# A change to a kernel

A Trainium2 kernel in Tile. Each change is traced through the code before it is run; then its result is given, and at the end why.

## The reference

~~~python
import numpy as np
def setup_inputs():
    batch, seq_len, in_dim, out_dim = 16, 2048, 256, 256
    rank = 16
    return {
        "x": np.random.randn(batch, seq_len, in_dim).astype(np.float32),
        "W": np.random.randn(in_dim, out_dim).astype(np.float32) * 0.02,
        "lora_A": np.random.randn(in_dim, rank).astype(np.float32) * 0.02,
        "lora_B": np.random.randn(rank, out_dim).astype(np.float32) * 0.02,
        "lora_E": np.random.randn(rank).astype(np.float32),
        "scale": np.float32(1.0),
    }
def reference(x: np.ndarray, W: np.ndarray, lora_A: np.ndarray, lora_B: np.ndarray,
              lora_E: np.ndarray, scale: float) -> np.ndarray:
    batch, seq_len, in_dim = x.shape
    out_dim = W.shape[1]
    x_flat = x.reshape(-1, in_dim)
    y = x_flat @ W
    lora_out = x_flat @ lora_A
    lora_out = lora_out * lora_E
    lora_out = lora_out @ lora_B
    y = y + scale * lora_out
    return y.reshape(batch, seq_len, out_dim).astype(np.float32)
import numpy as _np_drawn
_drawn = setup_inputs
def setup_inputs():
    _np_drawn.random.seed(8457646)
    return _drawn()
~~~

## The kernel

This version passes the check below.

~~~python
from contextlib import ExitStack
import concourse.bass as bass
import concourse.tile as tile
from concourse import bass_utils, mybir
from concourse.masks import make_identity
from concourse._compat import with_exitstack
PLAN = [16] + [32] * 7 + [16]
ROWS, SLOTS = 32, 6
LEAD = 6
AFTER = {2: [6, 7, 8]}
CG = 2
@with_exitstack
def kernel_body(
    ctx: ExitStack,
    tc: tile.TileContext,
    x: bass.AP,
    W: bass.AP,
    lora_A: bass.AP,
    lora_B: bass.AP,
    lora_E: bass.AP,
    scale: bass.AP,
    out: bass.AP,
):
    nc = tc.nc
    P = 128
    FP32 = mybir.dt.float32
    BF16 = mybir.dt.bfloat16
    x_flat = x.flatten_outer_dims()
    out_flat = out.flatten_outer_dims()
    N, K = x_flat.shape
    M = out_flat.shape[1]
    R = lora_B.shape[0]
    KC = K // P
    assert K == M and sum(PLAN) * P == N
    const = ctx.enter_context(tc.tile_pool(name="const", bufs=1))
    slots = ctx.enter_context(tc.tile_pool(name="slots", bufs=SLOTS))
    xTpool = ctx.enter_context(tc.tile_pool(name="xTpool", bufs=4))
    ps_setup = ctx.enter_context(tc.tile_pool(name="ps_setup", bufs=1, space=bass.MemoryType.PSUM))
    ps_xT = ctx.enter_context(tc.tile_pool(name="ps_xT", bufs=3, space=bass.MemoryType.PSUM))
    ps_y = ctx.enter_context(tc.tile_pool(name="ps_y", bufs=3, space=bass.MemoryType.PSUM))
    ctx.enter_context(tc.manual_schedule())
    starts = [sum(PLAN[:i]) * P for i in range(len(PLAN))]
    def rows_of(flat, i):
        b, r0 = PLAN[i], starts[i]
        return flat[r0:r0 + b * P, :].rearrange("(p b) k -> p b k", b=b)
    held = []
    def load(i):
        t = slots.tile([P, ROWS, K], FP32, name="xy")
        nc.sync.dma_start(out=t[:, :PLAN[i], :], in_=rows_of(x_flat, i))
        held.append(t)
    def store(i):
        nc.sync.dma_start(out=rows_of(out_flat, i), in_=held[i][:, :PLAN[i], :])
    w_sb = const.tile([P, KC, M], FP32)
    nc.sync.dma_start(out=w_sb, in_=W.rearrange("(c p) m -> p c m", p=P))
    a_sb = const.tile([P, KC, R], FP32)
    nc.scalar.dma_start(out=a_sb, in_=lora_A.rearrange("(c p) r -> p c r", p=P))
    b_sb = const.tile([R, M], FP32)
    nc.scalar.dma_start(out=b_sb, in_=lora_B)
    e_sb = const.tile([R, 1], FP32)
    nc.scalar.dma_start(out=e_sb, in_=lora_E[:, None])
    for i in range(LEAD):
        load(i)
    ident = const.tile([P, P], FP32)
    make_identity(nc, ident)
    b_bf = const.tile([R, M], BF16)
    nc.vector.tensor_copy(out=b_bf, in_=b_sb)
    ps_at = ps_setup.tile([R, KC, P], FP32, name="ps_at")
    for c in range(KC):
        nc.tensor.transpose(ps_at[:, c, :], a_sb[:, c, :], ident)
    ate = const.tile([R, KC, P], BF16)
    nc.vector.tensor_scalar(
        out=ate,
        in0=ps_at,
        scalar1=e_sb,
        scalar2=float(scale),
        op0=mybir.AluOpType.mult,
        op1=mybir.AluOpType.mult,
    )
    ps_aeb = ps_setup.tile([P, KC, M], FP32, name="ps_aeb")
    for c in range(KC):
        nc.tensor.matmul(ps_aeb[:, c, :], ate[:, c, :], b_bf, start=True, stop=True)
    weff = const.tile([P, KC, M], BF16)
    nc.vector.tensor_add(out=weff, in0=w_sb, in1=ps_aeb)
    groups = [(i, g) for i, b in enumerate(PLAN) for g in range(b // CG)]
    def transposed(i, g):
        psum_xt = ps_xT.tile([P, CG, KC, P], FP32, name="psum_xt")
        for j in range(CG):
            for c in range(KC):
                nc.tensor.transpose(
                    psum_xt[:, j, c, :],
                    held[i][:, g * CG + j, c * P:(c + 1) * P],
                    ident,
                )
        xt = xTpool.tile([P, CG, KC, P], BF16, name="xt")
        nc.vector.tensor_copy(out=xt, in_=psum_xt)
        return xt
    ready = transposed(*groups[0])
    for n, (i, g) in enumerate(groups):
        xt = ready
        if n + 1 < len(groups):
            ready = transposed(*groups[n + 1])
        psum_y = ps_y.tile([P, CG, M], FP32, name="psum_y")
        for j in range(CG):
            for c in range(KC):
                nc.tensor.matmul(
                    psum_y[:, j, :],
                    xt[:, j, c, :],
                    weff[:, c, :],
                    start=(c == 0),
                    stop=(c == KC - 1),
                )
        nc.scalar.copy(out=held[i][:, g * CG:(g + 1) * CG, :], in_=psum_y)
        if (g + 1) * CG == PLAN[i]:
            store(i)
            for later in AFTER.get(i, []):
                load(later)
_INS = ['x', 'W', 'lora_A', 'lora_B', 'lora_E', 'scale']
_OUTS = [((16, 2048, 256), 'float32')]
_NUMBERS = {'scale': 1.0}
def kernel(**inputs):
    import numpy as _np
    import concourse.bacc as _bacc
    import concourse.tile as _tile
    from concourse import mybir as _mybir
    from concourse.bass_utils import run_bass_kernel_spmd as _run
    nc = _bacc.Bacc("TRN2", target_bir_lowering=False, num_devices=1)
    arrays, args = {}, []
    for name in _INS:
        if name in _NUMBERS:
            args.append(_NUMBERS[name])
            continue
        a = _np.ascontiguousarray(inputs[name])
        if a.dtype.kind in "iu":
            a = a.astype(_np.int64)
        arrays[f"in_{name}_dram"] = a
        args.append(nc.dram_tensor(f"in_{name}_dram", a.shape, _mybir.dt.from_np(a.dtype), kind="ExternalInput").ap())
    for i, (shape, dtype) in enumerate(_OUTS):
        dt = _mybir.dt.from_np(_np.dtype(dtype))
        args.append(nc.dram_tensor(f"out_{i}_dram", shape, dt, kind="ExternalOutput").ap())
    with _tile.TileContext(nc) as tc:
        kernel_body(tc, *args)
    r = _run(nc, [arrays], core_ids=[0])
    got = tuple(r.results[0][f"out_{i}_dram"] for i in range(len(_OUTS)))
    return got[0]
~~~

## The check

Each version is built for the chip and then run in the instruction-level simulator with its race detector on. The run must end, and the outputs must be finite and agree with the reference within bounds. A version can fail by a data race, a semaphore race, a deadlock, NaN or inf, wrong values, a read of memory that it has not written, or a refusal by the build. The simulator fills memory that was never written with NaN and refuses most reads of bytes that still belong to an earlier tile. Tile gives a tile its slot at its first write; tiles of one tag take their slots in the order in which the code first writes them, while other ready work may be reordered; a deadlock over slots is found when the kernel is built.

## Change 1, to the kernel above

~~~diff
--- before.py
+++ after.py
@@ -1,30 +1,24 @@
-from contextlib import ExitStack
 import concourse.bass as bass
 import concourse.tile as tile
-from concourse import bass_utils, mybir
-from concourse.masks import make_identity
-from concourse._compat import with_exitstack
+from concourse import mybir
 PLAN = [16] + [32] * 7 + [16]
 ROWS, SLOTS = 32, 6
 LEAD = 6
 AFTER = {2: [6, 7, 8]}
 CG = 2
-@with_exitstack
-def kernel_body(
-    ctx: ExitStack,
-    tc: tile.TileContext,
-    x: bass.AP,
-    W: bass.AP,
-    lora_A: bass.AP,
-    lora_B: bass.AP,
-    lora_E: bass.AP,
-    scale: bass.AP,
-    out: bass.AP,
-):
+P = 128
+FP32 = mybir.dt.float32
+BF16 = mybir.dt.bfloat16
+class Count:
+    def __init__(self, nc, name):
+        self.sem = nc.alloc_semaphore(name)
+        self.total = 0
+    def by(self, ins, n=1):
+        self.total += n
+        ins.then_inc(self.sem, n)
+        return self.total
+def kernel_body(tc, x, W, lora_A, lora_B, lora_E, scale, out):
     nc = tc.nc
-    P = 128
-    FP32 = mybir.dt.float32
-    BF16 = mybir.dt.bfloat16
     x_flat = x.flatten_outer_dims()
     out_flat = out.flatten_outer_dims()
     N, K = x_flat.shape
@@ -32,88 +26,119 @@
     R = lora_B.shape[0]
     KC = K // P
     assert K == M and sum(PLAN) * P == N
-    const = ctx.enter_context(tc.tile_pool(name="const", bufs=1))
-    slots = ctx.enter_context(tc.tile_pool(name="slots", bufs=SLOTS))
-    xTpool = ctx.enter_context(tc.tile_pool(name="xTpool", bufs=4))
-    ps_setup = ctx.enter_context(tc.tile_pool(name="ps_setup", bufs=1, space=bass.MemoryType.PSUM))
-    ps_xT = ctx.enter_context(tc.tile_pool(name="ps_xT", bufs=3, space=bass.MemoryType.PSUM))
-    ps_y = ctx.enter_context(tc.tile_pool(name="ps_y", bufs=3, space=bass.MemoryType.PSUM))
-    ctx.enter_context(tc.manual_schedule())
     starts = [sum(PLAN[:i]) * P for i in range(len(PLAN))]
     def rows_of(flat, i):
         b, r0 = PLAN[i], starts[i]
         return flat[r0:r0 + b * P, :].rearrange("(p b) k -> p b k", b=b)
-    held = []
+    def sbuf(name, shape, dt):
+        return nc.alloc_sbuf_tensor(name, shape, dt).ap()
+    def psum(name, shape):
+        return nc.alloc_psum_tensor(name, shape, FP32).ap()
+    slots = [sbuf(f"xy{s}", [P, ROWS, K], FP32) for s in range(SLOTS)]
+    w_sb = sbuf("w_sb", [P, KC, M], FP32)
+    a_sb = sbuf("a_sb", [P, KC, R], FP32)
+    b_sb = sbuf("b_sb", [R, M], FP32)
+    e_sb = sbuf("e_sb", [R, 1], FP32)
+    b_bf = sbuf("b_bf", [R, M], BF16)
+    ate = sbuf("ate", [R, KC, P], BF16)
+    weff = sbuf("weff", [P, KC, M], BF16)
+    ident = sbuf("ident", [P, P], FP32)
+    xt = [sbuf(f"xt{k}", [P, CG, KC, P], BF16) for k in range(4)]
+    ps_at = psum("ps_at", [R, KC, P])
+    ps_aeb = psum("ps_aeb", [P, KC, M])
+    ps_xt = [psum(f"psum_xt{k}", [P, CG, KC, P]) for k in range(3)]
+    ps_y = [psum(f"psum_y{k}", [P, CG, M]) for k in range(3)]
+    s_w, s_a, s_b, s_e = (Count(nc, f"s_{k}") for k in "wabe")
+    s_ld = [Count(nc, f"s_ld{i}") for i in range(len(PLAN))]
+    s_st = [Count(nc, f"s_st{i}") for i in range(len(PLAN))]
+    s_id, s_set, s_v, s_t, s_m, s_y = (
+        Count(nc, k) for k in ("s_id", "s_set", "s_v", "s_t", "s_m", "s_y"))
+    def slot(i):
+        return slots[i % SLOTS][:, :PLAN[i], :]
     def load(i):
-        t = slots.tile([P, ROWS, K], FP32, name="xy")
-        nc.sync.dma_start(out=t[:, :PLAN[i], :], in_=rows_of(x_flat, i))
-        held.append(t)
+        s_ld[i].by(nc.sync.dma_start(out=slot(i), in_=rows_of(x_flat, i)), 16)
     def store(i):
-        nc.sync.dma_start(out=rows_of(out_flat, i), in_=held[i][:, :PLAN[i], :])
-    w_sb = const.tile([P, KC, M], FP32)
-    nc.sync.dma_start(out=w_sb, in_=W.rearrange("(c p) m -> p c m", p=P))
-    a_sb = const.tile([P, KC, R], FP32)
-    nc.scalar.dma_start(out=a_sb, in_=lora_A.rearrange("(c p) r -> p c r", p=P))
-    b_sb = const.tile([R, M], FP32)
-    nc.scalar.dma_start(out=b_sb, in_=lora_B)
-    e_sb = const.tile([R, 1], FP32)
-    nc.scalar.dma_start(out=e_sb, in_=lora_E[:, None])
-    for i in range(LEAD):
-        load(i)
-    ident = const.tile([P, P], FP32)
-    make_identity(nc, ident)
-    b_bf = const.tile([R, M], BF16)
-    nc.vector.tensor_copy(out=b_bf, in_=b_sb)
-    ps_at = ps_setup.tile([R, KC, P], FP32, name="ps_at")
+        s_st[i].by(nc.sync.dma_start(out=rows_of(out_flat, i), in_=slot(i)), 16)
+    def spent(engine, count):
+        engine.wait_ge(count.sem, count.total).then_inc(count.sem, -count.total)
+    with tc.tile_critical(no_gpsimd_drain=True):
+        s_w.by(nc.sync.dma_start(out=w_sb, in_=W.rearrange("(c p) m -> p c m", p=P)), 16)
+        for i in range(LEAD):
+            load(i)
+    with tc.tile_critical(no_gpsimd_drain=True):
+        s_a.by(nc.scalar.dma_start(out=a_sb, in_=lora_A.rearrange("(c p) r -> p c r", p=P)), 16)
+        s_b.by(nc.scalar.dma_start(out=b_sb, in_=lora_B), 16)
+        s_e.by(nc.scalar.dma_start(out=e_sb, in_=lora_E[:, None]), 16)
+    tc.close()
+    tc.compile()
+    s_id.by(nc.gpsimd.memset(ident, 0.0))
+    nc.gpsimd.wait_ge(s_id.sem, 1)
+    s_id.by(nc.gpsimd.affine_select(
+        out=ident, in_=ident, compare_op=mybir.AluOpType.not_equal, fill=1.0, base=0,
+        pattern=[[-1, P]], channel_multiplier=1))
+    nc.vector.wait_ge(s_b.sem, 16)
+    s_v.by(nc.vector.tensor_copy(out=b_bf, in_=b_sb))
+    nc.tensor.wait_ge(s_a.sem, 16)
+    nc.tensor.wait_ge(s_id.sem, 2)
     for c in range(KC):
-        nc.tensor.transpose(ps_at[:, c, :], a_sb[:, c, :], ident)
-    ate = const.tile([R, KC, P], BF16)
-    nc.vector.tensor_scalar(
-        out=ate,
-        in0=ps_at,
-        scalar1=e_sb,
-        scalar2=float(scale),
-        op0=mybir.AluOpType.mult,
-        op1=mybir.AluOpType.mult,
-    )
-    ps_aeb = ps_setup.tile([P, KC, M], FP32, name="ps_aeb")
+        at_done = nc.tensor.transpose(ps_at[:, c, :], a_sb[:, c, :], ident)
+    s_set.by(at_done)
+    nc.vector.wait_ge(s_e.sem, 16)
+    nc.vector.wait_ge(s_set.sem, 1)
+    s_v.by(nc.vector.tensor_scalar(
+        out=ate, in0=ps_at, scalar1=e_sb, scalar2=float(scale),
+        op0=mybir.AluOpType.mult, op1=mybir.AluOpType.mult))
+    nc.tensor.wait_ge(s_v.sem, 2)
     for c in range(KC):
-        nc.tensor.matmul(ps_aeb[:, c, :], ate[:, c, :], b_bf, start=True, stop=True)
-    weff = const.tile([P, KC, M], BF16)
-    nc.vector.tensor_add(out=weff, in0=w_sb, in1=ps_aeb)
+        aeb_done = nc.tensor.matmul(ps_aeb[:, c, :], ate[:, c, :], b_bf, start=True, stop=True)
+    s_set.by(aeb_done)
+    nc.vector.wait_ge(s_w.sem, 16)
+    nc.vector.wait_ge(s_set.sem, 2)
+    ready0 = s_v.by(nc.vector.tensor_add(out=weff, in0=w_sb, in1=ps_aeb))
     groups = [(i, g) for i, b in enumerate(PLAN) for g in range(b // CG)]
-    def transposed(i, g):
-        psum_xt = ps_xT.tile([P, CG, KC, P], FP32, name="psum_xt")
+    def transposed(n):
+        i, g = groups[n]
+        if g == 0:
+            nc.tensor.wait_ge(s_ld[i].sem, 16)
         for j in range(CG):
             for c in range(KC):
-                nc.tensor.transpose(
-                    psum_xt[:, j, c, :],
-                    held[i][:, g * CG + j, c * P:(c + 1) * P],
-                    ident,
-                )
-        xt = xTpool.tile([P, CG, KC, P], BF16, name="xt")
-        nc.vector.tensor_copy(out=xt, in_=psum_xt)
-        return xt
-    ready = transposed(*groups[0])
+                done = nc.tensor.transpose(
+                    ps_xt[n % 3][:, j, c, :],
+                    slot(i)[:, g * CG + j, c * P:(c + 1) * P],
+                    ident)
+        s_t.by(done)
+        nc.vector.wait_ge(s_t.sem, n + 1)
+        if n >= 4:
+            nc.vector.wait_ge(s_m.sem, n - 3)
+        s_v.by(nc.vector.tensor_copy(out=xt[n % 4], in_=ps_xt[n % 3]))
+    transposed(0)
     for n, (i, g) in enumerate(groups):
-        xt = ready
         if n + 1 < len(groups):
-            ready = transposed(*groups[n + 1])
-        psum_y = ps_y.tile([P, CG, M], FP32, name="psum_y")
+            transposed(n + 1)
+        nc.tensor.wait_ge(s_v.sem, ready0 + n + 1)
+        if n >= 3:
+            nc.tensor.wait_ge(s_y.sem, n - 2)
         for j in range(CG):
             for c in range(KC):
-                nc.tensor.matmul(
-                    psum_y[:, j, :],
-                    xt[:, j, c, :],
-                    weff[:, c, :],
-                    start=(c == 0),
-                    stop=(c == KC - 1),
-                )
-        nc.scalar.copy(out=held[i][:, g * CG:(g + 1) * CG, :], in_=psum_y)
+                done = nc.tensor.matmul(
+                    ps_y[n % 3][:, j, :], xt[n % 4][:, j, c, :], weff[:, c, :],
+                    start=(c == 0), stop=(c == KC - 1))
+        s_m.by(done)
+        nc.scalar.wait_ge(s_m.sem, n + 1)
+        s_y.by(nc.scalar.copy(out=slot(i)[:, g * CG:(g + 1) * CG, :], in_=ps_y[n % 3]))
         if (g + 1) * CG == PLAN[i]:
+            nc.sync.wait_ge(s_y.sem, n + 1)
             store(i)
             for later in AFTER.get(i, []):
+                nc.sync.wait_ge(s_st[later - SLOTS].sem, 16)
                 load(later)
+    for count in [s_a, s_id, s_v] + s_ld:
+        spent(nc.tensor, count)
+    for count in [s_b, s_e, s_w, s_set, s_t]:
+        spent(nc.vector, count)
+    spent(nc.scalar, s_m)
+    for count in [s_y] + s_st:
+        spent(nc.sync, count)
 _INS = ['x', 'W', 'lora_A', 'lora_B', 'lora_E', 'scale']
 _OUTS = [((16, 2048, 256), 'float32')]
 _NUMBERS = {'scale': 1.0}
~~~

### Trace

1. The diff, in order.
- Imports, decorator and ExitStack go; `P`, `FP32`, `BF16` become globals; `Count` wraps a semaphore and a running total.
- Pools become fixed tensors: six `xy` slots, constants, `xt` x4, and PSUM `ps_at`, `ps_aeb`, `ps_xt` x3, `ps_y` x3. `manual_schedule` goes.
- 28 semaphores: w, a, b, e, nine `s_ld`, nine `s_st`, and `s_id s_set s_v s_t s_m s_y`.
- The input DMAs for W, A, B, E and tiles 0 to 5 sit in two `tile_critical` blocks, then `tc.close()` and `tc.compile()`.
- `make_identity` becomes memset plus `affine_select`; the setup gets hand waits.
- The group loop gets hand waits; `spent` subtracts every total at the end.

2. Names and arguments. `kernel_body(tc, *args)` passes x, W, A, B, E, 1.0, out, which matches the new signature. No remaining line uses ExitStack, `held` or a pool.

3. SBUF bytes per partition. Slots 6 x 32 x 256 x 4 = 196608. Then w 2048, a 128, b 1024, e 4, b_bf 512, ate 512, weff 1024, ident 512, xt 4 x 1024 = 4096. The sum is 206468. The Trainium skill's SBUF page gives about 208 KiB usable, so about 6,300 bytes remain.

4. PSUM. `ps_at` is 2 x 128 x 4 = 1024 bytes; the other seven are 2048 each. Padded to banks that is exactly eight banks. Question: could `alloc_psum_tensor` pack `ps_at` tightly, so that all later tensors straddle banks and `ps_xt[0]` shares a bank with `ps_xt[1]`? Then TensorE writing one while VectorE reads the other would collide. The printed lines do not show the allocator's padding. The bump allocator is described as giving disjoint bank ranges to tensors with overlapping lifetimes, which speaks against this. It remains a residual risk.

5. Identity. The memset raises `s_id` to 1, `nc.gpsimd.wait_ge(s_id.sem, 1)` separates it from `affine_select`, which raises it to 2. The expression is p - j; not_equal keeps 0 and the diagonal gets 1.0. TensorE waits for 2 before any transpose. Both GpSimd instructions touch SBUF only.

6. Setup on VectorE. `b_bf` waits `s_b` 16 and makes `s_v` 1. `ate` waits `s_e` 16 and `s_set` 1, raised by the last of two transposes; matmuls complete in program order, so the first is covered too. It makes `s_v` 2. TensorE waits `s_v` 2, covering both `ate` and `b_bf`. The two `ps_aeb` matmuls use disjoint columns with start=True and accumulate nothing further, so clearing bits loses nothing. `weff` waits `s_w` 16 and `s_set` 2 and has one PSUM input. `ready0` = 3.

7. First trips. There are 256 / 2 = 128 groups. `transposed(0)`: TensorE waits `s_ld[0]` 16, writes `ps_xt[0]`, `s_t` 1; VectorE waits 1, writes `xt[0]`, `s_v` 4. Trip 0: `transposed(1)`, then TensorE waits 3 + 0 + 1 = 4, does the matmuls, `s_m` 1. ScalarE waits 1, copies to the slot, `s_y` 1. The wait for 4 also covers `weff`.

8. Is `ps_xt[n % 3]` free? `transposed(n)` has no explicit wait for the VectorE read of n-3. It is issued in trip n-1, after trip n-2's wait for `s_v` of 3 + n - 1, so copies 0 through n-2 are complete. For n = 3, trip 1 waited for 5: copies 0 and 1 are done, and only copy 0 is needed. The same holds at n = 64 and n = 127.

9. `xt[n % 4]`: VectorE at n = 4 waits `s_m` 1, the matmuls of group 0; at 127 it waits 124, group 123. `ps_y[n % 3]`: TensorE at n = 3 waits `s_y` 1, ScalarE's copy of group 0; at 127 it waits 125, copy 124. Both indices name the previous user.

10. Slot bytes within a tile. ScalarE overwrites group n's x after `s_m` n + 1. That increment follows group n's transposes on TensorE, whose matmuls finish in order. `transposed(n + 1)` reads other columns, so no live x is lost.

11. Slot reuse. Tiles 6, 7, 8 take slots 0, 1, 2. After store(2), sync waits `s_st[0]`, `s_st[1]`, `s_st[2]` at 16 before the respective loads. Each store was preceded by `s_y` at its last group: 8, 24, 40. Thus earlier readers and writers of the slot are finished. Each DMA has its own semaphore, so the shared-count trap in the Trainium skill's DMA page does not arise; full 16 means landed. Tile 8 has 16 rows; load and store use the same `slot(8)`.

12. Could this hang? The first wait for a late load is `transposed` of tile 6's first group, in the trip of tile 5's last group, before its matmuls. Load 6 needs only stores through 2, whose groups are long past. VectorE's wait for `s_m` n - 3 names matmuls that TensorE issues before transposes n. Sync's waits follow ScalarE and its own stores only. No cycle appears.

13. Is each final subtraction ordered with waits on other engines? `s_m` is cleared by ScalarE at 128; VectorE's last wait (124) precedes its copy 127, which raises `s_v` to 131, which TensorE needs before the matmuls making `s_m` 128. `s_y` is cleared by sync at 128; TensorE's last wait (125) precedes matmuls 127, which precede copy 127. `s_id` is cleared by TensorE at 2, which GpSimd reaches only after its own wait for 1. All others are waited on by the clearing engine alone. All six groups of counts are in the `spent` lists, and each total is reached: `s_v` 131, `s_t` 128, `s_set` 2, DMAs 16.

14. Boundary. The loads of W, A, B, E and tiles 0 to 5 are emitted inside the criticals; all other code, the stores and loads 6, 7, 8 included, follows `tc.close()`. Semaphores travel across it. What `close` and `compile` emit, how leaving the context afterwards behaves, and whether a negative `then_inc` is accepted are not shown by the printed lines. Nothing printed contradicts them. Sync waits for all nine stores before ending.

15. Weighing. Every cross-engine edge that Tile drew has a hand-written counterpart, with consistent values. The riskiest new access is the transpose into `ps_xt[n % 3]` without its own wait; `nc.tensor.wait_ge(s_v.sem, ready0 + n + 1)` of the trip before closes it. The remaining risk lies in PSUM placement and the close/compile boundary. The forecast is that the version passes.

Verdict before the run: it passes the check (chance of passing: 82 in 100).

### Result

The version passed the check. It also gave the right result on a Trainium2 chip.

## Why change 1 passed

A near version failed with a semaphore race:

~~~text
SemaphoreRace: DVE (I-2103) decrements semaphore 126:s_m from 128 to 0 and is not ordered after Activation (I-2059)'s wait for it >= 126, which this update can make false again: on hardware the wait may pass before that, after it, or never.
~~~

From that version to this one:

~~~diff
--- before.py
+++ after.py
@@ -133,9 +133,10 @@
                 nc.sync.wait_ge(s_st[later - SLOTS].sem, 16)
                 load(later)
-    for count in [s_a, s_id, s_v, s_y] + s_ld:
+    for count in [s_a, s_id, s_v] + s_ld:
         spent(nc.tensor, count)
-    for count in [s_b, s_e, s_w, s_set, s_t, s_m]:
+    for count in [s_b, s_e, s_w, s_set, s_t]:
         spent(nc.vector, count)
-    for count in s_st:
+    spent(nc.scalar, s_m)
+    for count in [s_y] + s_st:
         spent(nc.sync, count)
 _INS = ['x', 'W', 'lora_A', 'lora_B', 'lora_E', 'scale']
~~~

The version holds because each running total is subtracted by an engine whose own final wait already follows every other engine's wait on that semaphore.

The easiest place to break is the tail. `spent(nc.scalar, s_m)` puts the subtraction on ScalarE, whose `s_m` waits up to 128 are its own. VectorE's last `s_m` wait is for 124 and precedes its copy 127. That copy makes `s_v` 131, which TensorE awaits before the matmuls that make `s_m` 128.

The near version subtracted `s_m` on VectorE. Reaching 128 there proves matmuls 127. Of ScalarE's progress these waited only for `s_y` 125, so ScalarE is known to be past its wait for 125 and no further. The message names exactly the next one, `>= 126`, as unordered with DVE's decrement from 128 to 0.

The near version also subtracted `s_y` on TensorE, while sync's wait for `s_y` 128 before the last store had no order with it. That pair is likely a second race, since the message does not name it. With `[s_y] + s_st` on sync, TensorE's last `s_y` wait, 125, precedes copy 127, which raises `s_y` to the 128 that sync awaits.

The rule comes from the message: a decrement must be ordered after every wait it could make false again.

The trace in hindsight. The forecast was right. Step 13 decided it: it traced `s_m` at 128 back to VectorE's wait for 124, and `s_y` at 128 back to TensorE's wait for 125. The near version instead needed orders after ScalarE's last `s_m` waits and sync's last `s_y` wait, and it lacked them; here those waits belong to the subtracting engines themselves. Steps 8, 9 and 11 closed the buffer reuse with correct indices and values. Step 4 on PSUM placement and step 14 on `tc.close()`, `tc.compile()` and the negative `then_inc` rested on lines not printed. The simulator pass shows that the build accepts them and that no bank conflict was reported; the right result on the chip shows that this placement and boundary worked in that run.

To carry over. When hand-written semaphores are reset at the end of a kernel, list every engine that waits on each one and check that the resetting engine's final wait follows all those waits, not merely all the increments.
